# A change to a kernel

A Trainium2 kernel in raw Bass. Each change is traced through the code before it is run; then its result is given, and at the end why.

## The inputs

From the reference program:

~~~python
D_MODEL = 1024
BATCH = 1
SEQ = 512
DEPTH = 2
N_MEM = 256
BLOCK_Q = 128
MIX_WIDTH = D_MODEL
MEM_WIDTH = D_MODEL // 4
MAIN_WIDTH = MIX_WIDTH - MEM_WIDTH
MEM_HEADS = 4
MEM_DIM = MEM_WIDTH // MEM_HEADS
MLA_V = 64
MLA_HEADS = MAIN_WIDTH // MLA_V
MLA_NOPE = 64
MLA_ROPE = 32
MLA_QK = MLA_NOPE + MLA_ROPE
Q_LORA = 384
KV_LORA = 256
ROPE_THETA = 10000.0
MAX_POS_OFFSET = 4096
FOX_DIM = 64
FOX_HEADS = MAIN_WIDTH // FOX_DIM
EPS = 1e-6
N_A = (DEPTH + 1) // 2
N_B = DEPTH // 2
A_IN = Q_LORA + KV_LORA + MLA_ROPE + MEM_WIDTH + MIX_WIDTH
B_IN = 3 * MAIN_WIDTH + FOX_HEADS + MEM_WIDTH + MIX_WIDTH
CHUNK = 64
HGRN_BLOCK = 16
SB_BLOCK = 128
N_EVEN = (DEPTH + 1) // 2
N_ODD = DEPTH // 2
A_HEADS = 4
A_DK = 128
A_DV = 128
A_QK = A_HEADS * A_DK
A_V = A_HEADS * A_DV
B_HEADS = 4
B_HD = 128
B_WIDTH = B_HEADS * B_HD
P_EVEN = 2 * A_QK + 2 * A_V + 3 * B_WIDTH
MIX_EVEN = A_V + B_WIDTH
C_HEADS = 8
C_DQK = 64
C_DV = 128
C_QK = C_HEADS * C_DQK
C_V = C_HEADS * C_DV
def setup_inputs(seed=0):
    out = dict(first_inputs(seed))
    for name, value in second_inputs(seed + 1).items():
        if name != "x":
            out[name + "_2"] = value
    return out
def setup_inputs(seed=0):
    import zlib
    import numpy as np
    out = dict(_drawn_inputs(seed))
    spreads = {}
    factors = {'norm_pre': 2.839,
     'norm_post': 4.898,
     'mem_norm': 8.0,
     'q_norm_a': 6.825,
     'kv_norm_a': 4.431,
     'ada_b_2': 2.892,
     'norm_mix_g_2': 8.0,
     'norm_ffn_g_2': 8.0,
     'hgrn_norm_g_2': 8.0,
     'odd_conv_b_2': 64.0,
     'odd_norm_g_2': 64.0,
     'ffn_conv_b_2': 21.402,
     'final_g_2': 8.195,
     'odd_conv_w_2': 5.505}
    for name, (base, spread) in spreads.items():
        noise = np.random.default_rng([zlib.crc32(name.encode()), seed]).standard_normal(out[name].shape)
        drawn = base * np.exp(spread * noise) if base else spread * noise
        out[name] = jnp.asarray(drawn.astype(out[name].dtype))
    for name, factor in factors.items():
        out[name] = (out[name] * factor).astype(out[name].dtype)
    return out
~~~

## The kernel

This version passes the check below. Parts that the changes do not touch are left out, as marked.

~~~python
from contextlib import ExitStack
import numpy as np
import concourse.bass as bass
from concourse import mybir
P = 128
S = 512
NB = S // P
D = 1024
KT = D // P
M = 256
DEPTH = 2
EPS = 1e-6
HEADS = 12
MEM_HEADS = 4
Q_LORA, KV_LORA, ROPE, NOPE = 384, 256, 32, 64
MLA_SCALE = float(NOPE + ROPE) ** -0.5
HD = 64
# ... lines 18 to 21 left out
HG_HEADS = 4
ML_HEADS = 8
# ... lines 24 to 26 left out
ROT = 6
# ... lines 28 to 38 left out
WIDE = [S - P * j for j in range(NB)]
OFF = [0, 512, 896, 1152]
PACK = sum(WIDE)
# ... lines 42 to 61 left out
C_ID, C_ONE, C_NINCL, C_NONE, C_CAUSAL, C_ROT, C_FREQ = 0, 128, 256, 384, 512, 640, 672
# ... lines 63 to 83 left out
    before = np.where(t <= s, -1e30, 0.0).astype(np.float32)
# ... lines 85 to 91 left out
    def add(chunks, per=0):
# ... lines 93 to 144 left out
        self.eng, self.seen = eng, {}
    def wait_ge(self, sem, value):
        if self.seen.get(sem.name, 0) < value:
            self.eng.wait_ge(sem, value)
            self.seen[sem.name] = value
class Chain:
    def __init__(self, eng, sem):
        self.eng, self.sem, self.n = eng, sem, 0
# ... lines 153 to 157 left out
    def link(self, ins):
        self.step(ins)
        self.settle()
def two_block_kernel(nc, a, out):
# ... lines 162 to 165 left out
    with ExitStack() as ctx:
        def sb(name, shape, dt=F32):
            return ctx.enter_context(nc.sbuf_tensor(name, shape, dt))
        def sem(name):
            return ctx.enter_context(nc.semaphore(name))
        banks = [ctx.enter_context(nc.psum_tensor(f"bank{n}", [P, S], F32)) for n in range(8)]
        ssq_bank, mod_bank = banks[ROT], banks[ROT + 1]
        x = sb("x", [P, KT, S])
        ring = sb("ring", [P, RING, KT * CHUNK])
        consts = sb("consts", [P, C_COLS])
        masks = sb("masks", [P, (len(HG_LEVELS) + 1) * P], U8)
        identb = sb("identb", [P, P], BF16)
        causal = sb("causal", [P, P], BF16)
        not_before = sb("not_before", [P, P], BF16)
        vecs = sb("vecs", [P, VEC_TILES * P])
        cs = sb("cs", [P, KT])
        acc = sb("acc", [P, ACC, CHUNK])
        mod = sb("mod", [P, 6 * KT * DEPTH])
        gmod = sb("gmod", [P, 4, KT])
        sq = sb("sq", [P, 2, S])
        var = sb("var", [P, S])
        rstd = var
        mx = sb("mx", [P, 2, NB])
        nmx = sb("nmx", [P, 2, NB])
# ... lines 190 to 195 stand in the diff
        slab = sb("slab", [P, 120 * 256])
        base = nc.sbuf_base - 120 * 1024
        def at(name, kb, *shape, dt=F32):
            return nc.alloc_sbuf_tensor_at(name, [P, *shape], dt, offset=base + int(kb * 1024))
        def pair(name, kh, kl, *shape):
            return at(name + "h", kh, *shape, dt=F32R), at(name + "l", kl, *shape, dt=F32R)
        ident = consts[:, C_ID:C_ID + P]
        ones = consts[:, C_ONE:C_ONE + P]
# ... lines 204 to 241 left out
        soft = [at("soft0", 16, PACK), at("soft1", 72, PACK)]
        lnb = at("lnb", 24, PACK)
        stick = [at("stick0", 104, PACK), at("stick1", 77, PACK)]
# ... lines 245 to 252 left out
        xo = pair("xo", 0, 16, KT, S)
        tmp_o = at("tmp_o", 32, 2, S)
        yo = pair("yo", 0, 16, KT, S)
        qk_raw = at("qk_raw", 36, KT, S + 3)
        qkc = at("qkc", 53, KT, S)
# ... lines 258 to 269 stand in the diff
            tile, row, _ = VEC_ROWS[name]
            return vecs[:, tile * P + row + n:tile * P + row + n + 1]
        loaded_x, loaded_m, loaded_masks = sem("loaded_x"), sem("loaded_m"), sem("loaded_masks")
        loaded_c, loaded_p = sem("loaded_constants"), sem("loaded_positions")
# ... lines 274 to 276 left out
        emptied = {"act": sem("emptied_by_act"), "dve": sem("emptied_by_dve"),
                   "scores": sem("scores_emptied_by_act")}
        sq_ready, sq_used, sq_added = sem("square_ready"), sem("square_summed"), sem("square_pair_added")
        ssq_taken, var_ready, rstd_ready = sem("ssq_taken"), sem("inverse_ready"), sem("rstd_ready")
# ... lines 281 to 284 left out
        cs_ready, mod_ready, const_ready = sem("silu_c_ready"), sem("mod_ready"), sem("bf16_constants")
# ... lines 286 to 294 left out
        soft_log, soft_ready, soft_masked = sem("softplus_log"), sem("softplus_ready"), sem("softplus_masked")
        stick_sums = sem("stick_sums")
        sq_heads, head_inv, rstd_heads, y_heads = (sem("head_squares"), sem("head_inverse"), sem("head_rstd"),
                                                   sem("head_output_ready"))
# ... lines 299 to 304 stand in the diff
        conv_ready, gelu_ready = sem("conv_ready"), sem("gelu_ready")
        stored, out_normed = sem("stored"), sem("out_normed")
        tiles, index, chunks, rotation = [], {}, [], []
        released, tile_chunk, mark = [], [], {}
        def wait_emptied(eng, key):
            _, owner, nth, _ = tiles[index[key]]
            eng.wait_ge(emptied[owner], nth + 1)
# ... lines 312 to 322 left out
        def _(eng):
            pe = Engine(eng)
            owned = {"act": 0, "dve": 0, "scores": 0}
            counts = {"sq": 0, "sq_sum": 0, "ada": 0, "sum": 0, "hn": 0, "part": 0}
            def bank(key, owner):
                if len(rotation) >= ROT:
                    _, who, nth, _ = tiles[rotation[-ROT]]
                    pe.wait_ge(emptied[who], nth + 1)
                rotation.append(len(tiles))
                return opened(key, owner, banks[(len(rotation) - 1) % ROT])
            def side(key, owner, last):
                if last is None:
                    pe.wait_ge(ssq_taken, counts["hn"])
                else:
                    wait_emptied(pe, last)
# ... lines 338 to 344 left out
            def done(ins):
                ins.then_inc(filled, 1)
            def chunk(stage):
                n = len(chunks)
                name, _, kt, cols = plan[n]
                assert name == stage, (name, stage)
                chunks.append("pe")
                while len(chunks) < len(plan) and plan[len(chunks)][0] == "ada":
                    chunks.append("ada")
                    counts["ada"] += 1
                m = len(released)
                released.append(None)
                pe.wait_ge(wl_ready, m + 1)
                return m, [v[:, m % SPLIT, 0:kt * cols].rearrange("p (t n) -> p t n", t=kt) for v in (wh, wl)]
            def chunk_done(m, part=None):
                released[m] = (filled, len(tiles)) if part is None else (w_part, part)
            def ada_sums(lag):
                while counts["sum"] < counts["ada"] - lag:
                    j = counts["sum"]
                    pe.wait_ge(ada_done, j + 1)
                    if j >= ADA_FIRST:
                        pe.wait_ge(mod_ready, 2)
                    for half in range(2):
                        mm = eng.matmul(mod_bank[:, 2 * j + half:2 * j + half + 1],
                                        acc[:, j % ACC, half * P:(half + 1) * P], ones[:, 0:1], start=True, stop=True)
                    mm.then_inc(ada_summed, 1)
                    counts["sum"] += 1
            def three(o, ws, cols, xs, k, toks, first, last, swap=False):
                for i, (a_, b_) in enumerate(((0, 0), (0, 1), (1, 0))):
                    w, xx = ws[a_][:, k, cols], xs[b_][:, k, toks]
                    l_, r_ = (xx, w) if swap else (w, xx)
                    mm = eng.matmul(o, l_, r_, start=(first and i == 0), stop=(last and i == 2))
                return mm
            def features(key, owner, ws, cols, xs, kts, ready, n=S):
                b = bank(key, owner)
                for k in range(kts):
                    pe.wait_ge(xl_ready, SPLIT_AT[ready] + k + 1)
                    mm = three(b[0:cols.stop - cols.start, 0:n], ws, cols, xs, k, slice(0, n), k == 0, k == kts - 1)
                done(mm)
            def tokens(key, owner, ws, cols, xs, kts, blk, ready):
                b = bank(key, owner)
                pe.wait_ge(xl_ready, SPLIT_AT[ready] + kts)
                for k in range(kts):
                    mm = three(b[:, 0:cols.stop - cols.start], ws, cols, xs, k, slice(blk * P, (blk + 1) * P),
                               k == 0, k == kts - 1, swap=True)
                done(mm)
            def ssq(t, total):
                i = counts["sq"]
                pe.wait_ge(sq_ready, i + 1)
                if t == 0:
                    pe.wait_ge(ssq_taken, counts["hn"])
# ... lines 396 to 399 left out
            def ssq_summed():
                pe.wait_ge(ssq_taken, counts["hn"])
# ... lines 402 to 404 left out
                pe.wait_ge(sq_added, counts["sq_sum"])
                eng.matmul(ssq_bank[:, :], ones, sq_sum[:, :], start=True, stop=False).then_inc(sq_used, 1)
                for t in (KT - 2, KT - 1):
                    ssq(t, KT)
            def wide(keys, owner, ws, xs, kts, ready, n=S):
                bs = [bank(key, owner) for key in keys]
                for k in range(kts):
                    pe.wait_ge(xl_ready, SPLIT_AT[ready] + k + 1)
                    for t, b in enumerate(bs):
                        mm = three(b[:, 0:n], ws, slice(t * P, (t + 1) * P), xs, k, slice(0, n), k == 0, k == kts - 1)
                        if k == kts - 1:
                            done(mm)
            def project(stage, nchunks, owner, ready, xs, tok=False, lag=None):
                t = 0
                for _ in range(nchunks):
                    m, ws = chunk(stage)
                    cols = ws[0].shape[2]
                    if tok:
                        for b in range(NB):
                            tokens((stage, t, b), owner, ws, slice(0, cols), xs, KT, b, ready)
                        t += 1
                    elif cols == CHUNK:
                        wide([(stage, t), (stage, t + 1)], owner, ws, xs, KT, ready)
                        t += 2
                    else:
                        features((stage, t), owner, ws, slice(0, cols), xs, KT, ready)
                    chunk_done(m)
                    if lag is not None:
                        ada_sums(lag)
# ... lines 434 to 516 left out
            def attention(l):
                def scores(h):
# ... lines 519 to 521 left out
                    for g, blocks in enumerate(BLOCKS):
                        b = bank(("s", l, h, g), "act")
                        for i in blocks:
                            kd, n, at_col = (NOPE + ROPE, HD + 2)[l], keys(h, i), column(h, i)
                            first, last = i == blocks[0], i == blocks[-1]
                            if h < HEADS:
                                eng.matmul(b[:, at_col:at_col + n], qf[0:kd, h, i * P:n], kf[0:kd, h, 0:n],
                                           start=first, stop=False, skip_group_check=True)
                                mm = eng.matmul(b[:, at_col + i * P:at_col + n], identb[:, :], causal[:, :],
                                                start=False, stop=last, skip_group_check=True)
                            else:
                                g_ = h - HEADS
                                rows = slice(HD * (g_ % 2), HD * (g_ % 2) + HD)
                                mm = eng.matmul(b[:, at_col:at_col + n], qm[rows, g_ // 2, i * P:(i + 1) * P],
                                                km[rows, l, g_ // 2, :], start=first, stop=last,
                                                skip_group_check=True)
# ... lines 538 to 552 left out
                def apply(h):
# ... lines 554 to 559 left out
                    for j in range(nk):
                        first = j * P if h < HEADS else 0
                        v = v1[:, j, h * HD:(h + 1) * HD] if h < HEADS else vm[:, l, j, (h - HEADS) * HD:(h - HEADS + 1) * HD]
                        mm = eng.matmul(o[:, first:S], v, probsT[:, par, j, first:S], start=(j == 0), stop=(j == nk - 1))
# ... lines 564 to 577 left out
            def out_first(l):
                stage, ready = ("out_a", "out_b")[l], ("y_a", "y_b")[l]
# ... lines 580 to 611 left out
            def level(name, lhs, rhs):
                for h in range(HG_HEADS):
                    b = bank(name + (h,), "dve")
                    for j in range(NB):
                        c = slice(j * P, (j + 1) * P)
                        mm = eng.matmul(b[:, c], lhs[:, h, c], rhs[:, h, c], start=(j == 0), stop=(j == NB - 1),
                                        skip_group_check=True)
                    done(mm)
            def diagonal():
                pe.wait_ge(hg_ready, HG_HEADS)
# ... lines 622 to 625 left out
            def outer(n):
                pe.wait_ge(hx_ready, n + 1)
                for h in range(HG_HEADS):
                    b = bank(("lv", n, h), "dve")
                    X = hx[n % 2]
# ... lines 631 to 634 left out
                    for i, (keys, at_col, toks) in enumerate(pairs):
                        mm = eng.matmul(b[:, at_col:at_col + toks.stop - toks.start], X[:, h, keys], X[:, h, toks],
# ... lines 637 to 655 left out
            for h in range(HG_HEADS):
# ... lines 657 to 663 left out
                eng.matmul(b[:, 3 * P:S], va[:, 2, hs], at_1[:, h, P:2 * P], start=False, stop=False,
                           skip_group_check=True)
                eng.matmul(b[:, M:S], va[:, 0, hs], at_2[:, h, 0:M], start=False, stop=False, skip_group_check=True)
                done(eng.matmul(b[:, M:S], va[:, 1, hs], at_2[:, h, M:S], start=False, stop=True,
                                skip_group_check=True))
            def stick_scores(h):
                wait_emptied(pe, ("even.kb", 3))
                for j in range(3):
                    zs[h % 2][j] = bank(("z", h, j), "scores")
                    for i in range(j, NB):
                        nb, c0 = TRI_BANK[i]
                        if nb == j:
                            mm = eng.matmul(zs[h % 2][j][:, c0:c0 + WIDE[i]], kb[:, h, i * P:(i + 1) * P],
                                            qb[:, h, i * P:S], start=(c0 == 0), stop=(i == NB - 1 or j < 2),
                                            skip_group_check=True)
                    done(mm)
            def stick_later_keys(h):
                pe.wait_ge(soft_masked, h + 1)
                sp = soft[h % 2]
                for j in range(NB):
# ... lines 684 to 687 left out
                    mm = eng.matmul(zs[h % 2][nb][:, c0:c0 + WIDE[j]], nincl, src, start=False, stop=(j == NB - 1),
                                    skip_group_check=True)
                    for i in range(j):
                        nb, c0 = TRI_BANK[i]
                        lo = c0 + (j - i) * P
                        mm = eng.matmul(zs[h % 2][nb][:, lo:lo + WIDE[j]], nones, src, start=False,
                                        stop=(j == NB - 1), skip_group_check=True)
                mm.then_inc(stick_sums, 1)
            def stick_apply(h):
                b = side(("so", h), "act", ("so", h - 1) if h else ("hs", HG_HEADS - 1))
                wait_emptied(pe, ("z", h, 2))
                for j in range(NB):
                    mm = eng.matmul(b[:, j * P:S], vb[:, j, h * P:(h + 1) * P],
                                    stick[h % 2][:, OFF[j]:OFF[j] + WIDE[j]], start=(j == 0), stop=(j == NB - 1))
                done(mm)
            def head_squares(h):
                b = side(("hs", h), "dve", ("hs", h - 1) if h else None)
                pe.wait_ge(sq_heads, h + 1)
# ... lines 706 to 714 left out
            chunk_done(m)
            mark["hgrn"] = len(released)
            for h in range(1, HG_HEADS):
# ... lines 718 to 721 left out
            stick_scores(2)
            stick_later_keys(1)
            stick_scores(3)
            stick_apply(1)
            for h in (2, 3):
                stick_later_keys(h)
                stick_apply(h)
            def out_second(stage, parts, xs, ready, last=True):
                for c in range(4):
                    bs = [bank(stage + (2 * c + t,), "dve") for t in range(2)]
                    k0 = 0
                    for i in range(parts):
                        m, ws = chunk(stage[0])
                        tile_chunk[-1] = tile_chunk[-2] = m
                        kt = ws[0].shape[1]
                        order = [(k, t) for k in range(kt) for t in range(2)]
                        if c == 3 and i == parts - 1:
                            order.sort(key=lambda kt_: (kt_[1], kt_[0]))
                        for k, t in order:
                            pe.wait_ge(xl_ready, SPLIT_AT[ready] + k0 + k + 1)
                            for b in bs[t:t + 1]:
                                first, end = k0 + k == 0, (i == parts - 1 and k == kt - 1)
                                for j, (a_, b_) in enumerate(((0, 0), (0, 1), (1, 0))):
                                    mm = eng.matmul(b[:, :], ws[a_][:, k, t * P:(t + 1) * P], xs[b_][:, k0 + k, :],
                                                    start=(first and j == 0), stop=(end and j == 2))
                                if end:
                                    done(mm)
                        k0 += kt
                        if i < parts - 1:
                            mm.then_inc(w_part, 1)
                            counts["part"] += 1
                            chunk_done(m, counts["part"])
                        else:
                            chunk_done(m)
                    if counts["sum"] < 48:
                        ada_sums(1)
                if last:
                    ssq_summed()
            out_second(("even_out",), 1, ye, "y_even")
            def ffn(l):
                for part, (lo, hi) in enumerate(FFN_PARTS):
                    for t in range(lo, hi, 2):
                        for g, owner in (("a", "act"), ("g", "dve")):
                            m, ws = chunk(f"ffn{l}.{g}")
                            wide([("f" + g, l, t + i) for i in range(2)], owner, ws, xf, KT, f"x_ffn{l}")
                            chunk_done(m)
# ... lines 768 to 771 left out
                    out_second((f"ffn{l}.out", part), 2, hsp, f"ffn{l}/{part}", last=(part == 1))
            ffn(0)
            m, ws = chunk("odd.gates")
            features(("og_rows",), "act", ws, slice(0, 80), xo, KT, "x_odd")
# ... lines 776 to 782 stand in the diff
            for j in range(NB):
                t = eng.transpose(b[:, j * ML_HEADS:(j + 1) * ML_HEADS], grow[4][0:8, j * P:(j + 1) * P],
                                  ident[0:8, 0:8])
            done(t)
# ... lines 787 to 796 stand in the diff
                    for i in range(j, NB):
                        nb, c0 = TRI_BANK[i]
                        if nb == j:
                            mm = eng.matmul(b[:, c0:c0 + WIDE[i]], qkc[rows, 4 + h // 2, i * P:(i + 1) * P],
# ... lines 801 to 833 stand in the diff
                for j in range(NB):
                    b = bank(("out", j, half), "dve")
                    pe.wait_ge(out_normed, KT // 2 * (half + 1))
                    for k in range(4):
                        t = eng.transpose(b[:, k * P:(k + 1) * P], out_n[:, 4 * half + k, j * P:(j + 1) * P], ident)
                    done(t)
            assert len(chunks) == len(plan)
        def take(eng, key, owner):
            n = index[key]
            assert tiles[n][1] == owner
            eng.wait_ge(filled, n + 1)
            return tiles[n][3]
        def peek(eng, key):
            n = index[key]
            eng.wait_ge(filled, n + 1)
            return tiles[n][3]
        def transposed(eng, who, l, h, owner):
            par = h % 2
            for g in (0, 1) if owner == "act" else (2,):
# ... lines 853 to 860 left out
                ins.then_inc(emptied[owner], 1)
# ... lines 862 to 887 left out
        def _(eng):
# ... lines 889 to 897 left out
            def split_weights(upto):
                while used["w"] < min(upto, len(released)):
# ... lines 900 to 905 left out
                    eng.activation(wh[:, m % SPLIT, 0:w], ring[:, n % RING, 0:w], ACT.Copy).then_inc(wh_ready, 1)
                    used["w"] += 1
            def empty(key, out, func=ACT.Copy, part=None, owner="act", **kw):
                split_weights(tile_chunk[index[key]] + 2)
                b = take(act, key, owner)
                eng.activation(out, b[:, :] if part is None else b[part], func, **kw).then_inc(emptied[owner], 1)
            def high(src, dst, sem_in=None, value=0):
                if sem_in is not None:
                    act.wait_ge(sem_in, value)
                eng.activation(dst, src, ACT.Copy).then_inc(xh_ready, 1)
# ... lines 916 to 919 left out
            def square(src, t=None):
# ... lines 921 to 923 left out
                eng.activation(sq[:, i % 2, :], src, ACT.Square).then_inc(sq_ready, 1)
# ... lines 925 to 931 left out
            def root(n=S):
                k = used["norm"]
                act.wait_ge(var_ready, k + 1)
                eng.activation(rstd[:, 0:n], var[:, 0:n], ACT.Sqrt).then_inc(rstd_ready, 1)
# ... lines 936 to 994 left out
            def attention(l):
                split_weights(mark[f"att{l}"] + 2)
                for h in range(16 + 1):
                    if h < 16:
                        par = h % 2
                        scale = (MLA_SCALE, 1.0)[l] if h < HEADS else HD ** -0.5
# ... lines 1001 to 1014 left out
            def out_first(l):
                stage = ("out_a", "out_b")[l]
# ... lines 1017 to 1057 left out
            for name, dst, scale in (("in_b.q", qf, HD ** -0.5), ("in_b.k", kf, 1.0)):
                if dst is kf:
                    act.wait_ge(frows_moved, 16 * 2 * HEADS)
                for t in range(6):
# ... lines 1062 to 1064 left out
                    eng.activation(dst[0:HD, 2 * t + 1, :], b[HD:P, :], ACT.Copy, scale=scale
                                   ).then_inc(emptied["act"], 1)
            attention(1)
            out_first(1)
            act.wait_ge(mod_ready, 2)
# ... lines 1070 to 1078 left out
            eng.activation(lbt[:, 1, :], lbt[:, 0, :], ACT.Exp).then_inc(lb_exp, 1)
            for t in range(4):
                empty(("even.qa", t), hq[:, t, :])
            for t in range(4):
# ... lines 1083 to 1085 left out
                eng.activation(hk[:, t, :], b[:, :], ACT.Sigmoid, scale=-1.0).then_inc(emptied["act"], 1)
# ... lines 1087 to 1097 left out
            for h in range(HG_HEADS):
                b = take(act, ("ho", h), "act")
                eng.activation(hq[:, h, :], b[:, :], ACT.Square).then_inc(sq_heads, 1)
                eng.activation(hk[:, h, :], b[:, :], ACT.Copy).then_inc(emptied["act"], 1)
# ... lines 1102 to 1127 left out
            for h in range(HG_HEADS):
                act.wait_ge(head_inv, h + 1)
                eng.activation(hx[0][:, h, :], hx[0][:, h, :], ACT.Sqrt).then_inc(rstd_heads, 1)
# ... lines 1131 to 1136 left out
            def out_second(*stage):
                for t in range(KT):
                    split_weights(tile_chunk[index[stage + (t,)]] + 2)
                    wait_emptied(act, stage + (t,))
                    square(x[:, t, :], t)
                split_weights(tile_chunk[index[stage + (KT - 1,)]] + 3)
                root()
            for t in range(KT):
                if t < 4:
                    act.wait_ge(y_heads, t + 1)
# ... lines 1147 to 1151 left out
            def ffn(l):
# ... lines 1153 to 1174 left out
                out_second(f"ffn{l}.out", 1)
            ffn(0)
            act.wait_ge(mod_ready, 4)
            shift(1, 0, tmp_o, xo)
            empty(("og_rows",), grow[0][0:16, :], ACT.Identity, part=(slice(64, 80), slice(0, S)), bias=bf[0:16, 1:2])
            act.wait_ge(gates_moved, 16)
            log_of(grow[1][0:8, :], grow[2][0:8, :], g_log)
# ... lines 1182 to 1228 stand in the diff
            ffn(1)
        @block.vector
        def _(eng):
            dve = Engine(eng)
            chain = Chain(eng, dve_step)
            used = {"sq": 0, "norm": 0, "ada": 0, "x": 0, "squares": 0, "pairs": 0}
            ada_at = [n for n, c in enumerate(plan) if c[0] == "ada"]
            def ada_steps(count):
                for _ in range(count):
# ... lines 1238 to 1246 left out
                    for k in range(1, KT):
                        ins = eng.scalar_tensor_tensor(out=s, in0=w[:, k, :], scalar=cs[:, k:k + 1], in1=s,
# ... lines 1249 to 1254 left out
            def add_squares(pair):
                i = used["squares"]
                dve.wait_ge(sq_ready, i + 2)
                if pair == 0:
                    ins = eng.tensor_tensor(sq_sum[:, :], sq[:, i % 2, :], sq[:, (i + 1) % 2, :], ALU.add)
                else:
                    dve.wait_ge(sq_added, used["pairs"])
                    chain.link(eng.tensor_tensor(sq_sum[:, :], sq_sum[:, :], sq[:, i % 2, :], ALU.add))
                    ins = eng.tensor_tensor(sq_sum[:, :], sq_sum[:, :], sq[:, (i + 1) % 2, :], ALU.add)
# ... lines 1264 to 1266 left out
            def inverse(count, width, n=S, squares=None):
# ... lines 1268 to 1272 left out
                eng.tensor_scalar(var[:, 0:n], ssq_bank[:, 0:n], 1.0 / width, EPS, ALU.mult, ALU.add
                                  ).then_inc(ssq_taken, 1)
                dve.wait_ge(ssq_taken, k + 1)
                eng.reciprocal(var[:, 0:n], var[:, 0:n]).then_inc(var_ready, 1)
                used["norm"] += 1
            def normed(count, width, src, dst, gains, ready, n=S, squares=None):
                inverse(count, width, n, squares)
                dve.wait_ge(rstd_ready, used["norm"])
                for t, g in enumerate(gains):
                    eng.scalar_tensor_tensor(out=dst[:, t, 0:n], in0=src[:, t, 0:n], scalar=g, in1=rstd[:, 0:n],
                                             op0=ALU.mult, op1=ALU.mult).then_inc(ready, 1)
            def low(src, dst, shift=None):
                used["x"] += 1
                dve.wait_ge(xh_ready, used["x"])
                hi, lo = dst
                hi = hi.bitcast(F32)
                if shift is None:
                    eng.tensor_tensor(lo, src, hi, ALU.subtract).then_inc(xl_ready, 1)
                else:
                    eng.scalar_tensor_tensor(out=lo, in0=src, scalar=shift, in1=hi, op0=ALU.add, op1=ALU.subtract
                                             ).then_inc(xl_ready, 1)
# ... lines 1294 to 1312 left out
            def empty(key, out, part=None):
                b = take(dve, key, "dve")
                eng.tensor_copy(out, b[:, :] if part is None else b[part]).then_inc(emptied["dve"], 1)
# ... lines 1316 to 1322 left out
            wait_emptied(dve, ("vec", VEC_TILES - 1))
# ... lines 1324 to 1350 left out
            eng.tensor_copy(identb[:, :], ident).then_inc(const_ready, 1)
# ... lines 1352 to 1372 left out
            def attention(l):
                for h in range(16 + 2):
                    par = h % 2
                    if h < 16:
                        scale = (MLA_SCALE, 1.0)[l] if h < HEADS else HD ** -0.5
# ... lines 1378 to 1394 left out
                    if h >= 2:
# ... lines 1396 to 1399 left out
                        ins = eng.tensor_tensor(gate[rows, g // 2, :], b[rows, :], gate[rows, g // 2, :], ALU.mult)
# ... lines 1401 to 1467 left out
            def level(n):
                half = 1 << n
                X = hx[n % 2]
# ... lines 1471 to 1490 left out
            dve.wait_ge(hg_ready, HG_HEADS)
# ... lines 1492 to 1507 left out
            def head_inverse(key, h, rs):
                b = take(dve, (key, h), "dve")
                eng.tensor_scalar(rs, b[:, :], 1.0 / P, EPS, ALU.mult, ALU.add).then_inc(emptied["dve"], 1)
                wait_emptied(dve, (key, h))
                eng.reciprocal(rs, rs).then_inc(head_inv, 1)
            def head_norms():
                for h in range(HG_HEADS):
                    dve.wait_ge(rstd_heads, h + 1)
# ... lines 1516 to 1518 left out
                    eng.tensor_tensor(y2[:, h, :], y2[:, h, :], hk[:, h, :], ALU.mult).then_inc(y_heads, 1)
            def softplus(h):
# ... lines 1521 to 1523 left out
                for j in range(3):
# ... lines 1525 to 1527 left out
                    ins = eng.scalar_tensor_tensor(out=soft[h % 2][:, c], in0=b[:, 0:n], scalar=0.0, in1=lnb[:, c],
# ... lines 1529 to 1537 left out
            def out_second(stage, l, part, summed=True):
                for t in range(KT):
                    b = take(dve, stage + (t,), "dve")
                    col = 48 * l + 8 * part + t
                    eng.scalar_tensor_tensor(out=x[:, t, :], in0=b[:, :], scalar=mod[:, col:col + 1],
                                             in1=x[:, t, :], op0=ALU.mult, op1=ALU.add).then_inc(emptied["dve"], 1)
                    if summed and t % 2 and t < KT - 2:
                        add_squares(t // 2)
                    if l == 0 and t % 2 and not summed:
                        ada_steps(1)
# ... lines 1548 to 1550 left out
            def ffn(l):
# ... lines 1552 to 1565 left out
                for part, (lo, hi) in enumerate(FFN_PARTS):
                    for t0 in range(lo, hi + 1, 2):
# ... lines 1568 to 1575 left out
                        if t0 < hi:
                            for t in (t0, t0 + 1):
# ... lines 1578 to 1580 left out
                                eng.tensor_tensor(prod[:, t % 2, :], b[:, :], gel[t % 2][:], ALU.mult
                                                  ).then_inc(emptied["dve"], 1)
# ... lines 1583 to 1595 left out
            eng.tensor_tensor(gr[6], gr[6], gr[5], ALU.add).then_inc(m_ready, 1)
            def wcol(k, t):
                return vec("odd_conv_w_2", KT * k + t)
            dve.wait_ge(qk_pads, 1)
            for t in range(KT):
                wait_emptied(dve, ("odd.qk", t))
                u = qkc[:, t, :]
                chain.link(eng.tensor_scalar(u, qk_raw[:, t, 0:S], wcol(0, t), vec("odd_conv_b_2", t),
                                             ALU.mult, ALU.add))
                for k in range(1, 4):
                    ins = eng.scalar_tensor_tensor(out=u, in0=qk_raw[:, t, k:k + S], scalar=wcol(k, t), in1=u,
                                                   op0=ALU.mult, op1=ALU.add)
                    if k < 3:
                        chain.link(ins)
                    else:
                        ins.then_inc(qk_conv, 1)
# ... lines 1612 to 1654 stand in the diff
            normed(3, D, x, out_n, [vec("final_g_2", t) for t in range(KT)], out_normed, squares=2)
            for half in range(2):
                for j in range(NB):
                    empty(("out", j, half), out_tok[:, j, half * S:(half + 1) * S])
        @block.gpsimd
        def _(eng):
# ... lines 1661 to 1663 left out
            def low_weights(upto):
                while low_done[0] < min(upto, len(released)):
                    m = low_done[0]
                    n = pe_at[m]
                    w = plan[n][2] * plan[n][3]
                    pool.wait_ge(wh_ready, m + 1)
                    eng.tensor_tensor(wl[:, m % SPLIT, 0:w], ring[:, n % RING, 0:w],
                                      wh[:, m % SPLIT, 0:w].bitcast(F32), ALU.subtract).then_inc(wl_ready, 1)
                    low_done[0] += 1
# ... lines 1673 to 1711 left out
            def triangle(v, op, last):
# ... lines 1713 to 1716 left out
                ins.then_inc(last, 1)
            low_weights(mark["hgrn"] + 1)
            for h in range(4):
                pool.wait_ge(soft_ready, h + 1)
                triangle(soft[h % 2], ALU.is_gt, soft_masked)
                low_weights(mark["hgrn"] + 2)
# ... lines 1723 to 1727 left out
            low_weights(tile_chunk[index[("even_out", KT - 1)]] + 3)
            zero_pads(3 * KT + 1)
            low_weights(tile_chunk[index[("ffn0.out", 1, KT - 1)]] + 3)
            pool.wait_ge(scaled, 4 * KT + 1)
            eng.memset(qk_raw[:, :, 0:3], 0.0).then_inc(qk_pads, 1)
# ... lines 1733 to 1750 stand in the diff
def kernel(**inputs):
    import concourse.bacc as bacc
    from concourse.bass_utils import run_bass_kernel_spmd as run
    arrays = {name: np.ascontiguousarray(v) for name, v in inputs.items()}
# ... lines 1755 to 1762 left out
~~~

## The check

Each version is built for the chip and then run in the instruction-level simulator with its race detector on. The run must end, and the outputs must be finite and agree with the reference within bounds. A version can fail by a data race, a semaphore race, a deadlock, NaN or inf, wrong values, a read of memory that it has not written, or a refusal by the build. The simulator fills memory that was never written with NaN and refuses most reads of bytes that still belong to an earlier tile.

## Change 1, to the kernel above

~~~diff
--- before.py
+++ after.py
@@ -190,6 +190,7 @@
         rsum = sb("rsum", [P, 2, NB])
         rinv = sb("rinv", [P, 2, NB])
         bf = sb("bf", [16, 2])
+        one_hot = sb("one_hot", [P, 2 * ML_HEADS - 1])
         lbt = sb("lbt", [P, 4, HG_HEADS])
         wh = sb("wh", [P, SPLIT, KT * CHUNK], F32R)
         wl = sb("wl", [P, SPLIT, KT * CHUNK], F32R)
@@ -258,12 +259,10 @@
         vo = at("vo", 69, NB, D)
         og = at("og", 85, KT, S)
         grow = [at(f"grow{n}", 112 + 2 * n if n < 4 else 101 + 2 * (n - 4), S) for n in range(8)]
-        dec = [at("dec0", 0, PACK), at("dec1", 5, PACK)]
-        floor_b = [at("floor0", 10, S), at("floor1", 12, S)]
-        den, deni = at("den", 14, S), at("deni", 16, S)
-        hsq = at("hsq", 18, 4, S)
-        hrs = [v[:, n, :] for v in (at("hrs0", 27, 4, S), at("hrs1", 112, 4, S)) for n in range(4)]
-        ngcol = at("ngcol", 26, NB, ML_HEADS)
+        dec = [at("dec0", 109, PACK), at("dec1", 114, PACK)]
+        ngcol = at("ngcol", 119, NB, ML_HEADS)
+        hsq = at("hsq", 32, 2, S)
+        den_sq, head_rs = grow[4], grow[6]
         ho = at("ho", 36, KT, S)
         out_n, out_tok = at("out_n", 0, KT, S), at("out_tok", 16, NB, D)
         def vec(name, n=0):
@@ -299,6 +298,8 @@
         gates_moved, g_log = sem("gates_moved"), sem("gate_log")
         grows_ready, m_ready = sem("gate_rows_ready"), sem("gate_maxima_ready")
         floor_rows, gated = sem("floor_rows"), sem("head_output_gated")
+        hot_set, den_summed, ms_summed = sem("one_hot_set"), sem("head_den_summed"), sem("head_squares_summed")
+        den_squared, ml_var, ml_rs = sem("den_squared"), sem("head_variances"), sem("head_scales")
         dec_exp, dec_masked = sem("decay_exp"), sem("decay_masked")
         qk_conv, qk_silu, qk_pads, pads = sem("qk_conv"), sem("qk_ready"), sem("qk_pads"), sem("conv_pads")
         post_scaled, mem_normed, cq_normed = sem("post_scaled"), sem("mem_normed"), sem("cq_normed")
@@ -776,7 +777,6 @@
             chunk_done(m)
             project("odd.qk", 4, "act", "x_odd", xo)
             project("odd.v", 4, "act", "x_odd", xo, tok=True)
-            project("odd.og", 4, "act", "x_odd", xo)
             mark["mlstm"] = len(released)
             pe.wait_ge(grows_ready, 1)
             b = bank(("gcol",), "dve")
@@ -787,10 +787,8 @@
             def ml_weights(h):
                 pick = ident[0:8, h:h + 1].to_broadcast([8, P])
                 b = bank(("mb", h), "act")
+                pe.wait_ge(m_ready, 1)
                 done(eng.matmul(b[:, :], pick, grow[5][0:8, :], start=True, stop=True))
-                b = bank(("eb", h), "act")
-                pe.wait_ge(floor_rows, 1)
-                done(eng.matmul(b[:, :], pick, grow[7][0:8, :], start=True, stop=True))
                 rows = slice(64 * (h % 2), 64 * (h % 2) + 64)
                 for j in range(3):
                     b = bank(("qk", h, j), "dve")
@@ -801,33 +799,59 @@
                                             qkc[rows, h // 2, i * P:S], start=(c0 == 0), stop=(i == NB - 1 or j < 2),
                                             skip_group_check=True)
                     done(mm)
+            def hot(h):
+                return one_hot[:, ML_HEADS - 1 - h:2 * ML_HEADS - 1 - h]
             def ml_apply(h):
                 W = dec[h % 2]
-                bd = bank(("den", h), "dve")
+                bn = bank(("num", h), "act")
                 wait_emptied(pe, ("qk", h, 2))
-                for j in range(NB):
-                    mm = eng.matmul(bd[:, j * P:S], ones, W[:, OFF[j]:OFF[j] + WIDE[j]], start=(j == 0),
-                                    stop=(j == NB - 1))
-                done(mm)
-                bn = bank(("num", h), "dve")
                 for j in range(NB):
                     mm = eng.matmul(bn[:, j * P:S], vo[:, j, h * P:(h + 1) * P], W[:, OFF[j]:OFF[j] + WIDE[j]],
                                     start=(j == 0), stop=(j == NB - 1))
                 done(mm)
+                if h == 0:
+                    pe.wait_ge(ssq_taken, counts["hn"])
+                    pe.wait_ge(hot_set, 2)
+                for j in range(NB):
+                    mm = eng.matmul(ssq_bank[0:ML_HEADS, j * P:S], hot(h), W[:, OFF[j]:OFF[j] + WIDE[j]],
+                                    start=(h == 0 and j == 0), stop=(h == ML_HEADS - 1 and j == NB - 1),
+                                    skip_group_check=True)
+                mm.then_inc(den_summed, 1)
             def ml_squares(h):
-                b = bank(("ms", h), "dve")
+                if h == 0:
+                    pe.wait_ge(mod_ready, 4)
                 pe.wait_ge(sq_heads, HG_HEADS + h + 1)
-                done(eng.matmul(b[:, :], ones, hsq[:, h % 4, :], start=True, stop=True))
+                eng.matmul(mod_bank[0:ML_HEADS, :], hot(h), hsq[:, h % 2, :], start=(h == 0),
+                           stop=(h == ML_HEADS - 1)).then_inc(ms_summed, 1)
+            def ml_scale(h):
+                pick = ident[0:8, h:h + 1].to_broadcast([8, P])
+                b = bank(("yb", h), "dve")
+                pe.wait_ge(ml_rs, 1)
+                done(eng.matmul(b[:, :], pick, head_rs[0:8, :], start=True, stop=True))
+            og_chunk = []
+            def og_tile(t):
+                if t % 2 == 0:
+                    og_chunk.append(chunk("odd.og"))
+                m, ws = og_chunk[-1]
+                features(("odd.og", t), "act", ws, slice(t % 2 * P, (t % 2 + 1) * P), xo, KT, "x_odd")
+                if t % 2:
+                    chunk_done(m)
             pe.wait_ge(qk_silu, KT)
-            wait_emptied(pe, ("odd.og", KT - 1))
+            wait_emptied(pe, ("odd.v", 3, NB - 1))
             for h in range(ML_HEADS + 1):
                 if h < ML_HEADS:
                     ml_weights(h)
+                if h < KT - 2:
+                    og_tile(h)
                 if h >= 1:
                     ml_apply(h - 1)
                 if h >= 2:
                     ml_squares(h - 2)
+            og_tile(KT - 2)
             ml_squares(ML_HEADS - 1)
+            og_tile(KT - 1)
+            for h in range(ML_HEADS):
+                ml_scale(h)
             out_second(("odd_out",), 1, yo, "y_odd")
             ffn(1)
             for half in range(2):
@@ -1182,47 +1206,46 @@
             for t in range(KT):
                 empty(("odd.qk", t), qk_raw[:, t, 3:3 + S])
             act.wait_ge(m_ready, 1)
-            eng.activation(grow[7][0:8, :], grow[6][0:8, :], ACT.Exp, scale=-1.0).then_inc(floor_rows, 1)
+            eng.activation(grow[7][0:8, :], grow[6][0:8, :], ACT.Exp, scale=-2.0).then_inc(floor_rows, 1)
             for s in range(4):
                 for b in range(NB):
                     empty(("odd.v", s, b), vo[:, b, CHUNK * s:CHUNK * (s + 1)], part=half_bank)
             for t in range(KT):
                 act.wait_ge(qk_conv, t + 1)
                 eng.activation(qkc[:, t, :], qkc[:, t, :], ACT.Silu).then_inc(qk_silu, 1)
-            for t in range(KT):
-                empty(("odd.og", t), og[:, t, :], ACT.Sigmoid)
             split_weights(mark["mlstm"] + 2)
             wait_emptied(act, ("gcol",))
+            def og_gate(t):
+                empty(("odd.og", t), og[:, t, :], ACT.Sigmoid)
             def head_square(h):
-                wait_emptied(act, ("num", h))
-                if h >= 4:
-                    peek(act, ("ms", h - 4))
-                eng.activation(hsq[:, h % 4, :], ho[:, h, :], ACT.Square).then_inc(sq_heads, 1)
+                b = take(act, ("num", h), "act")
+                if h >= 2:
+                    act.wait_ge(ms_summed, h - 1)
+                eng.activation(hsq[:, h % 2, :], b[:, :], ACT.Square).then_inc(sq_heads, 1)
+                eng.activation(ho[:, h, :], b[:, :], ACT.Copy).then_inc(emptied["act"], 1)
             for h in range(ML_HEADS):
                 b = take(act, ("mb", h), "act")
                 if h >= 2:
-                    peek(act, ("num", h - 2))
+                    act.wait_ge(den_summed, h - 1)
                 for j in range(NB):
                     ins = eng.activation(dec[h % 2][:, OFF[j]:OFF[j] + WIDE[j]], b[:, j * P:S], ACT.Relu,
                                          bias=ngcol[:, j, h:h + 1])
                 ins.then_inc(emptied["act"], 1)
                 wait_emptied(act, ("mb", h))
                 eng.activation(dec[h % 2][:], dec[h % 2][:], ACT.Exp, scale=-1.0).then_inc(dec_exp, 1)
-                if h >= 2:
-                    wait_emptied(act, ("den", h - 2))
-                empty(("eb", h), floor_b[h % 2][:])
+                if h < KT - 2:
+                    og_gate(h)
                 if h >= 1:
                     head_square(h - 1)
-            def head_root(h):
-                act.wait_ge(head_inv, HG_HEADS + h + 1)
-                eng.activation(hrs[h], hrs[h], ACT.Sqrt).then_inc(rstd_heads, 1)
-            for h in range(ML_HEADS - 2):
-                head_root(h)
             head_square(ML_HEADS - 1)
+            act.wait_ge(den_summed, ML_HEADS)
+            eng.activation(den_sq[0:8, :], ssq_bank[0:8, :], ACT.Square).then_inc(den_squared, 1)
+            og_gate(KT - 2)
+            og_gate(KT - 1)
+            act.wait_ge(ml_var, 1)
+            eng.activation(head_rs[0:8, :], head_rs[0:8, :], ACT.Sqrt).then_inc(ml_rs, 1)
             for t in range(KT):
-                if t >= ML_HEADS - 2:
-                    head_root(t)
-                act.wait_ge(y_heads, HG_HEADS + t + 1)
+                wait_emptied(act, ("yb", t))
                 high(og[:, t, :], yo[0][:, t, :])
             out_second("odd_out")
             shift(1, 3, tmp_f, xf)
@@ -1612,43 +1635,34 @@
             b = take(dve, ("gcol",), "dve")
             eng.tensor_scalar(ngcol.rearrange("p a b -> p (a b)"), b[:, 0:NB * ML_HEADS], -1.0, None, ALU.mult
                               ).then_inc(emptied["dve"], 1)
+            fl = grow[7][0:8, :]
+            dve.wait_ge(floor_rows, 1)
+            eng.tensor_scalar(fl, fl, EPS, None, ALU.mult).then_inc(floor_rows, 1)
+            for h in range(ML_HEADS):
+                dve.wait_ge(dec_masked, h + 1)
+                W = dec[h % 2]
+                for j in range(3):
+                    b = take(dve, ("qk", h, j), "dve")
+                    n = S if j == 0 else 384
+                    c = slice(OFF[j], OFF[j] + n)
+                    eng.scalar_tensor_tensor(out=W[:, c], in0=b[:, 0:n], scalar=64.0 ** -0.5, in1=W[:, c],
+                                             op0=ALU.mult, op1=ALU.mult).then_inc(emptied["dve"], 1)
+            ds, rs = den_sq[0:8, :], head_rs[0:8, :]
+            dve.wait_ge(den_squared, 1)
+            dve.wait_ge(floor_rows, 2)
+            chain.link(eng.scalar_tensor_tensor(out=ds, in0=ds, scalar=EPS, in1=fl, op0=ALU.mult, op1=ALU.max))
+            dve.wait_ge(ms_summed, ML_HEADS)
+            chain.link(eng.scalar_tensor_tensor(out=rs, in0=mod_bank[0:8, :], scalar=1.0 / P, in1=ds, op0=ALU.mult,
+                                                op1=ALU.add))
+            eng.reciprocal(rs, rs).then_inc(ml_var, 1)
             for h in range(ML_HEADS + 1):
                 if h < ML_HEADS:
-                    dve.wait_ge(dec_masked, h + 1)
-                    W = dec[h % 2]
-                    for j in range(3):
-                        b = take(dve, ("qk", h, j), "dve")
-                        n = S if j == 0 else 384
-                        c = slice(OFF[j], OFF[j] + n)
-                        eng.scalar_tensor_tensor(out=W[:, c], in0=b[:, 0:n], scalar=64.0 ** -0.5, in1=W[:, c],
-                                                 op0=ALU.mult, op1=ALU.mult).then_inc(emptied["dve"], 1)
+                    b = take(dve, ("yb", h), "dve")
+                    dve.wait_ge(gated, h + 1)
+                    eng.scalar_tensor_tensor(out=og[:, h, :], in0=b[:, :], scalar=vec("odd_norm_g_2", h),
+                                             in1=og[:, h, :], op0=ALU.mult, op1=ALU.mult).then_inc(emptied["dve"], 1)
                 if h >= 1:
-                    g = h - 1
-                    b = take(dve, ("den", g), "dve")
-                    wait_emptied(dve, ("eb", g))
-                    chain.link(eng.tensor_tensor(den[:], b[:, :], floor_b[g % 2][:], ALU.max))
-                    eng.scalar_tensor_tensor(out=den[:], in0=b[:, :], scalar=-1.0, in1=den[:], op0=ALU.mult, op1=ALU.max
-                                             ).then_inc(emptied["dve"], 1)
-                    wait_emptied(dve, ("den", g))
-                    if g >= 1:
-                        wait_emptied(dve, ("num", g - 1))
-                    chain.link(eng.reciprocal(deni[:], den[:]))
-                    b = take(dve, ("num", g), "dve")
-                    eng.tensor_tensor(ho[:, g, :], b[:, :], deni[:], ALU.mult).then_inc(emptied["dve"], 1)
-                if h >= 2:
-                    head_inverse("ms", h - 2, hrs[h - 2])
-            def head_output(h):
-                dve.wait_ge(rstd_heads, HG_HEADS + h + 1)
-                dve.wait_ge(gated, h + 1)
-                eng.scalar_tensor_tensor(out=og[:, h, :], in0=og[:, h, :], scalar=vec("odd_norm_g_2", h),
-                                         in1=hrs[h], op0=ALU.mult, op1=ALU.mult).then_inc(y_heads, 1)
-            for h in range(2):
-                head_output(h)
-            head_inverse("ms", ML_HEADS - 1, hrs[ML_HEADS - 1])
-            for h in range(KT):
-                if h >= 2:
-                    head_output(h)
-                low(og[:, h, :], (yo[0][:, h, :], yo[1][:, h, :]))
+                    low(og[:, h - 1, :], (yo[0][:, h - 1, :], yo[1][:, h - 1, :]))
             out_second(("odd_out",), 1, 2)
             modulated(3, 1, 3, tmp_f, xf)
             ffn(1)
@@ -1733,18 +1747,23 @@
             low_weights(tile_chunk[index[("og_rows",)]] + 2)
             wait_emptied(pool, ("og_rows",))
             eng.dma_start(grow[1][0:8, :], grow[0][8:16, :]).then_inc(gates_moved, 16)
+            eng.memset(one_hot[:, :], 0.0).then_inc(hot_set, 1)
+            pool.wait_ge(hot_set, 1)
+            eng.memset(one_hot[:, ML_HEADS - 1:ML_HEADS], 1.0).then_inc(hot_set, 1)
             low_weights(mark["mlstm"] + 2)
             def gate_head(h):
                 wait_emptied(pool, ("num", h))
-                wait_emptied(pool, ("odd.og", KT - 1))
+                wait_emptied(pool, ("odd.og", h))
                 eng.tensor_tensor(og[:, h, :], og[:, h, :], ho[:, h, :], ALU.mult).then_inc(gated, 1)
             for h in range(ML_HEADS):
                 pool.wait_ge(dec_exp, h + 1)
                 triangle(dec[h % 2], ALU.is_ge, dec_masked)
+                if h in (2, 4):
+                    low_weights(mark["mlstm"] + 2 + h // 2)
                 if h >= 2:
                     gate_head(h - 2)
-            gate_head(ML_HEADS - 2)
-            gate_head(ML_HEADS - 1)
+            for h in range(ML_HEADS - 2, ML_HEADS):
+                gate_head(h)
             low_weights(tile_chunk[index[("odd_out", KT - 1)]] + 3)
             zero_pads(5 * KT + 1)
             low_weights(len(released))
~~~

### Trace

1. The diff in order.
 - `one_hot` [P,15] F32 is added (60 bytes per partition).
 - `dec` moves to 109/114 KB, `ngcol` to 119, `hsq` to 32 with 2 slots; `den_sq`=`grow[4]`, `head_rs`=`grow[6]`; `floor_b`, `den`, `deni`, `hrs` go.
 - Six semaphores are added.
 - PE: the `odd.og` projection moves into the head loop; `eb` goes; `m_ready` is waited; den sums go to `ssq_bank[0:8]`, square sums to `mod_bank[0:8]`; `num` changes owner to act; `ml_scale` (`yb`) is added.
 - ACT: floor scale is -2.0; `og_gate`, new `head_square`, `den_squared`, one root.
 - DVE: floor times EPS, the W loop alone, one variance, then `yb` and `low`.
 - Pool: `one_hot` memsets, `low_weights` at h=2 and 4, `gate_head` per tile.

2. Arithmetic. Old: y=num/d, d=max(|den|,exp(-m)), then y/sqrt(mean(y²)+EPS). New: num/sqrt(mean(num²)+EPS·d²). `fl`=EPS·exp(-2m); `ds`=max(EPS·den², fl)=EPS·d²; `rs`=ms/P+ds, reciprocal, Sqrt. `og`=sigmoid·num, then times `yb`, times the gain. The forms agree. Does exp(-2m) overflow? That needs m below about -44. The running maximum includes the token's own input gate, so a gate that low would be needed; the gate lines are left out and nothing printed suggests it.

3. One-hot. `one_hot[:, 7-h:15-h]` puts column 7 at position h: h=0 takes 7:15, position 0; h=7 takes 0:8, position 7. Output row h gets the sum over keys. Pool's memset of 0.0 gives `hot_set` 1, Pool waits, the 1.0 gives 2, PE waits 2. Ordered.

4. PSUM accumulation. In `ssq_bank[0:8]`, `start` is set only at h=0, j=0, covering all 512 columns; the others add. The Trainium skill's PSUM page says a start clears the bits over bank × quadrant; only one start occurs per bank here. `mod_bank` starts at h=0 over all columns. Other rows add zero. No second group opens in either: the six rotating banks are 0 to 5.

5. Who last used these two banks? `ssq_bank`: `pe.wait_ge(ssq_taken, counts["hn"])`. `mod_bank`: `pe.wait_ge(mod_ready, 4)`, all modulation taken. Afterwards `ssq_summed` does not wait for the ACT read of den. Does anything order it? `odd_out` matmuls wait `xl_ready`, which follows `yb`, `ml_rs`, `ml_var`, and DVE's wait on `den_squared`. Closed transitively. ACT reads only after `den_summed` 8, DVE only after `ms_summed` 8.

6. Slab bytes. `xo` 0–32 must now live through the og tiles; `dec` no longer sits there. `dec0` 109–114, `dec1` 114–119 (1280×4 = 5 KB each), `ngcol` 119–119.125. `grow[7]` ends at 109. These overlap `grow[0..3]` (112–120). ACT writes dec after `wait_emptied(act, ("gcol",))`, a DVE step behind `m_ready`; `ngcol` is written by DVE at that same point. Some readers of `grow[0..3]` are in omitted lines, but the final maxima carry `m_ready`, and the later printed users read only rows 4 to 7.

7. `hsq` 32–36 lies on `tmp_o`: its first write follows `num` 0, issued after PE waited for every x_odd `xl_ready`. `ho` 36–52 lies on `qk_raw`: ACT waited `qk_conv` 8 for Silu. `yo` on `xo`: `high` follows `yb` emptied, and `yb` follows og_tile(7) on PE, whose matmuls complete in order.

8. `grow[4]`: ACT writes after `gcol` is emptied. `grow[6]`: DVE writes after `floor_rows`, which the ACT read increments. `floor_rows` goes 1 by ACT, then 2 by DVE after waiting for 1: no alternative increment meets a wait. `grow[5]` on PE is covered by the new `m_ready` wait, replacing the one implied through the removed og wait.

9. The emptied counts require that each owner empties in PE's opening order. PE for act: mb0, og0, mb1, og1, num0, mb2, og2, num1 … mb5, og5, num4, mb6, num5, mb7, num6, num7, og6, og7. ACT: mb0, og0, mb1, og1, num0 … mb6, num5, mb7, num6, num7, og6, og7. Equal. DVE: gcol, 24 qk, 8 yb on both sides.

10. Rotation, numbering gcol=0: mb0=1, qk0=2–4, og0=5, mb1=6, qk1=7–9, og1=10, num0=11, mb2=12. num0 waits for og0, emptied right after dec_exp 1. qk1,1 waits for qk0,0, which needs dec_masked 1 from Pool: present. Middle: mb5=30, og5=34, num4=35; mb6=36 waits mb5. Last: num5=40 waits og5; mb7=41 waits num4 (head_square(4), needing `ms_summed` 3, from PE iteration 4); qk7,0=42 waits mb6, needing `den_summed` 5 from iteration 5. num7=46 waits num5; og6=47 waits mb7; og7=48 waits qk7,0; yb4=53 waits og6. No cycle.

11. Cross waits at the end. PE ml_squares(7) needs head_square(7), which needs `ms_summed` 6, i.e. squares(5) in iteration 7. ACT's og_gate(6), (7) need tiles 47, 48, opened before any `yb`. ACT's `ml_var` wait needs `ms_summed` 8, issued before og7. yb6 waits yb0 emptied, needing `gated` 1, from Pool iteration 2. All proceed.

12. Weights, m0=mark["mlstm"]. og chunks are m0..m0+3. ACT splits m0, m0+1 up front, m0+2 in og_gate(2), m0+3 in og_gate(4), m0+4 in og_gate(6). Pool lowers m0+2 at h=2 and m0+3 at h=4, after `triangle` of that head, so DVE is not held. PE needs m0+2 at iteration 4 and m0+3 after the loop. The slot wait lines are left out; with two slots m0+2 needs og1 filled, already true. Plan order qk, v, og, odd_out is unchanged.

13. Reuse of `dec`: `act.wait_ge(den_summed, h - 1)` is den(h-2), issued after num(h-2), so both reads are done; h=2 waits 1, h=7 waits 6. `hsq`: h=2 waits `ms_summed` 1, h=7 waits 6. `num` is read by Square then Copy; the inc is on the Copy and ScalarE is strict FIFO. `og`: ACT sigmoid, Pool after emptied og h, DVE after `gated`, ACT after `yb` emptied, DVE `low` after `xh_ready`.

14. Operand rules: each DVE op has at most one PSUM input; Pool touches SBUF only; K=128, M=8 and K=8, M=128 matmuls are in F32 with 512 columns at most. The chained `ds`, `rs` writes use `chain.link`, then a reciprocal. `fl` scaled in place is read after `floor_rows` 2. Growth is 60 bytes, small.

15. Weighing: no fault found. The riskiest new access is the den accumulation in `ssq_bank` outside the `ssq_taken` bookkeeping, closed by DVE's `dve.wait_ge(den_squared, 1)` ahead of everything feeding `odd_out`. Residual risk lies in the `grow[0..3]` overlap and the range of exp(-2m). The forecast is a pass.

Verdict before the run: it passes the check (chance of passing: 84 in 100).

### Result

The version passed the check. It also gave the right result on a Trainium2 chip.

## Why change 1 passed

A near version deadlocked:

~~~text
DeadlockException: Deadlock detected!
simulate(): machine quiescent with 47 timeline(s) still parked — deadlock:
  core 0 I-10146: parked on SemWait { wait: SyncWait { sync_type: semaphore, id: 122, ant_name: Some("weights_low_part"), wait_mode: sem_ge_imm, wait_value: Some(109), wait_reg: None }, receive_overhead_ns: 0 }
  core 0 I-12054: parked on SemWait { wait: SyncWait { sync_type: semaphore, id: 111, ant_name: Some("banks_filled"), wait_mode: sem_ge_imm, wait_value: Some(594), wait_reg: None }, receive_overhead_ns: 4 }
[cut]
~~~

From that version to this one:

~~~diff
--- before.py
+++ after.py
@@ -728,5 +728,5 @@
                 stick_later_keys(h)
                 stick_apply(h)
-            def out_second(stage, parts, xs, ready, last=True, ahead=None):
+            def out_second(stage, parts, xs, ready, last=True):
                 for c in range(4):
                     bs = [bank(stage + (2 * c + t,), "dve") for t in range(2)]
@@ -741,6 +741,4 @@
                         for k, t in order:
                             pe.wait_ge(xl_ready, SPLIT_AT[ready] + k0 + k + 1)
-                            if ahead is not None and c == 0 and t == 0:
-                                ahead(k0 + k)
                             for b in bs[t:t + 1]:
                                 first, end = k0 + k == 0, (i == parts - 1 and k == kt - 1)
@@ -853,7 +851,7 @@
             ml_squares(ML_HEADS - 1)
             og_tile(KT - 1)
-            for h in range(3):
+            for h in range(ML_HEADS):
                 ml_scale(h)
-            out_second(("odd_out",), 1, yo, "y_odd", ahead=lambda k: k + 3 < ML_HEADS and ml_scale(k + 3))
+            out_second(("odd_out",), 1, yo, "y_odd")
             ffn(1)
             for half in range(2):
@@ -1761,5 +1759,5 @@
                 pool.wait_ge(dec_exp, h + 1)
                 triangle(dec[h % 2], ALU.is_ge, dec_masked)
-                if h >= 2 and h % 2 == 0:
+                if h in (2, 4):
                     low_weights(mark["mlstm"] + 2 + h // 2)
                 if h >= 2:
~~~

Two places could have closed a cycle. Pool: chunk m0+4 (m0 = `mark["mlstm"]`) is split on ACT only in `og_gate(KT - 2)`, after `head_square(ML_HEADS - 1)`. That needs num 7, so `dec_masked` 8, which is Pool's triangle at h=7. `if h in (2, 4)` keeps Pool from asking for m0+4 earlier. The near version also called `low_weights` at h=6, up to m0+5, before triangle 7: Pool, DVE, PE and ACT then wait in a ring.

PE: all eight `ml_scale` now precede `out_second`. With `ahead`, the tiles opened as yb0–2, out0, out1, yb3…, while DVE empties every yb first. DVE's take of yb3 waits for `filled` at six past its value before yb0, because out0 and out1 were opened earlier; without them that count is reached only when yb5 is filled, at k=2. That matmul waits for the low part of head 2, which DVE writes only after yb3, so DVE stops after three empties (yb0–2). ACT's wait for yb3 needs six new empties and stays parked too. yb7 would also wait for out0's bank, filled only at k=7.

Either ring is enough by the code; the Pool ring is met first. The message's parked `weights_low_part` wait for 109 likely belongs to a waiter for the low part Pool never produced, but it names no engine, so the pairing is not pinned. Neither fault was run alone. The deciding rule comes from the code: in-order queues and counted semaphores.

The trace in hindsight. The forecast was right. Step 12 decided it: ACT splits m0+3 in og_gate(4) and m0+4 only in og_gate(6), while Pool asks for m0+2 and m0+3 alone, at h=2 and 4. Steps 9 to 11 recount correctly: opening and emptying orders match, num7=46, og7=48, yb4=53 waits og6=47, yb6 waits yb0. Step 12 rests on left-out lines for the slot wait and plan order, step 2 for the gate range, step 6 for readers of `grow[0..3]`. The pass settles the exp(-2m) range for this input and shows no race reported on the `grow[0..3]` overlap; the chip run also gave the right result.

To carry over. When weight splitting or small matmuls are moved ahead inside a multi-engine head loop, check that each prefetch's producer step does not depend on a later step of the waiting engine. Check too that each owner empties its tiles in the order PE opens them.
